# A change to a kernel

A Trainium2 kernel in raw Bass. Each change is traced through the code before it is run; then its result is given, and at the end why.

## The inputs

From the reference program:

~~~python
D_MODEL = 1024
BATCH = 1
SEQ = 2048
DEPTH = 1
HEAD_DIM = 64
MIX_WIDTH = D_MODEL
A_WIDTH = MIX_WIDTH // 4
A_HEADS = A_WIDTH // HEAD_DIM
CHUNK = 128
B_WIDTH = MIX_WIDTH // 2
B_HEADS = B_WIDTH // HEAD_DIM
B_KV_HEADS = B_HEADS // 4
KV_WIDTH = B_KV_HEADS * HEAD_DIM
WINDOW = 128
BLOCK = WINDOW
N_BUCKETS = 32
MAX_DISTANCE = 128
C_WIDTH = MIX_WIDTH - A_WIDTH - B_WIDTH
CONV_WIDTH = 31
IN_WIDTH = 2 * A_WIDTH + B_WIDTH + 2 * KV_WIDTH + 2 * C_WIDTH
N_EXPERTS = 32
N_GROUPS = 4
EXPERTS_PER_GROUP = N_EXPERTS // N_GROUPS
TOP_K = 2
D_EXPERT = D_MODEL // 2
MOE_BLOCK = 128
ALPHA = (2 * DEPTH) ** 0.25
BETA = (8 * DEPTH) ** -0.25
LN_EPS = 1e-5
ADA_SCALE = 0.2
NEG_INF = -1e30
kernel_name = 'hybrid_gmlp_swa_conformer_grouped_moe_encoder'
_drawn_inputs = setup_inputs
def setup_inputs(seed: int = 0) -> dict:
    key = jax.random.key(seed)
    ks = iter(jax.random.split(key, 40))
    def nrm(shape, s=1.0):
        return s * jax.random.normal(next(ks), shape, jnp.float32)
    L = DEPTH
    return {
        'x': nrm((BATCH, SEQ, D_MODEL)),
        'c': nrm((BATCH, D_MODEL)),
        'ada_w': nrm((L, D_MODEL, 6 * D_MODEL), ADA_SCALE * D_MODEL ** -0.5),
        'ada_b': nrm((L, 6 * D_MODEL), 0.02),
        'w_in': nrm((L, D_MODEL, IN_WIDTH), D_MODEL ** -0.5),
        'b_in': nrm((L, IN_WIDTH), 0.02),
        'gmlp_ln_g': 1.0 + nrm((L, A_WIDTH), 0.02),
        'gmlp_ln_b': nrm((L, A_WIDTH), 0.02),
        'gmlp_ws': nrm((L, A_HEADS, CHUNK, CHUNK), CHUNK ** -0.5),
        'gmlp_bs': 1.0 + nrm((L, A_HEADS, CHUNK), 0.02),
        'attn_sink': nrm((L, B_HEADS), 0.5),
        'conv_w': nrm((L, CONV_WIDTH, C_WIDTH), CONV_WIDTH ** -0.5),
        'conv_b': nrm((L, C_WIDTH), 0.02),
        'conv_ln_g': 1.0 + nrm((L, C_WIDTH), 0.02),
        'conv_ln_b': nrm((L, C_WIDTH), 0.02),
        'w_out': nrm((L, MIX_WIDTH, D_MODEL), BETA * MIX_WIDTH ** -0.5),
        'b_out': nrm((L, D_MODEL), 0.02),
        'ln_mix_g': 1.0 + nrm((L, D_MODEL), 0.02),
        'ln_mix_b': nrm((L, D_MODEL), 0.02),
        'w_gate': nrm((L, N_EXPERTS, D_MODEL, D_EXPERT), D_MODEL ** -0.5),
        'w_up': nrm((L, N_EXPERTS, D_MODEL, D_EXPERT), D_MODEL ** -0.5),
        'w_down': nrm((L, N_EXPERTS, D_EXPERT, D_MODEL), BETA * D_EXPERT ** -0.5),
        'ln_ffn_g': 1.0 + nrm((L, D_MODEL), 0.02),
        'ln_ffn_b': nrm((L, D_MODEL), 0.02),
        'rel_bias': nrm((N_BUCKETS, B_HEADS), 0.5),
        'router_w': nrm((D_MODEL, N_EXPERTS), D_MODEL ** -0.5),
        'router_bias': nrm((N_EXPERTS,), 0.01),
    }
def setup_inputs(seed=0):
    import zlib
    import numpy as np
    out = dict(_drawn_inputs(seed))
    spreads = {}
    factors = {'gmlp_ln_g': 3.631,
     'gmlp_ln_b': 4.599,
     'gmlp_bs': 3.406,
     'attn_sink': 8.0,
     'conv_ln_g': 3.731,
     'conv_ln_b': 6.593,
     'ln_ffn_g': 2.827,
     'ln_ffn_b': 2.91}
    for name, (base, spread) in spreads.items():
        noise = np.random.default_rng([zlib.crc32(name.encode()), seed]).standard_normal(out[name].shape)
        drawn = base * np.exp(spread * noise) if base else spread * noise
        out[name] = __import__('jax').numpy.asarray(drawn.astype(out[name].dtype))
    for name, factor in factors.items():
        out[name] = (out[name] * factor).astype(out[name].dtype)
    return out
~~~

## The kernel

This version passes the check below. Parts that the changes do not touch are left out, as marked.

~~~python
import math
from contextlib import ExitStack
import numpy as np
import concourse.bass as bass
from concourse import mybir
ALU = mybir.AluOpType
ACT = mybir.ActivationFunctionType
AX = mybir.AxisListType
F32 = mybir.dt.float32
F32R = mybir.dt.float32r
I32 = mybir.dt.int32
P = 128
# ... lines 13 to 15 left out
DC = D // P
# ... lines 17 to 19 left out
C_W, TAPS = 256, 31
HALO = TAPS // 2
CC = C_W // P
# ... lines 23 to 36 left out
HALF = 512
# ... lines 38 to 44 left out
WORD, N_ALL = range(TABLE_ROWS)
WORD_MAX = 16 * E - 1
# ... lines 47 to 133 left out
GATE, VALUE, SGU_V, SGU_U, KEY, VAL, QUERY = range(7)
CHUNK_KINDS = ((GATE, VALUE), (GATE, VALUE), (SGU_V, SGU_V), (SGU_U, SGU_U), (KEY, VAL), (QUERY, QUERY),
               (QUERY, QUERY))
CHUNK_PAIRS = len(CHUNK_KINDS)
CHUNKS = 2 * CHUNK_PAIRS
PER_HALF = 4 * CHUNK_PAIRS
UNITS = 2 * PER_HALF
MACROS = SEQ // HALF
QPAIRS = B_HEADS // 2
EDGE = 32
SPAN = SEQ // 2
CONV_FIRST = (0, SPAN - EDGE // 2)
CONV_COUNT = (SPAN - EDGE // 2, SPAN + EDGE // 2)
LN_WINDOWS = (((0, 512), (512, 496)), ((0, 352), (352, 344), (696, 344)))
# ... lines 148 to 155 stand in the diff
ADA_AHEAD = 2
WO_AT = 17
WO_ROWS = DC + 1
def unit_of(n):
    h, r = divmod(n, PER_HALF)
    return h, r // 4, r % 4 // 2, r % 2
def kind_of(n):
    _, p, _, side = unit_of(n)
    return CHUNK_KINDS[p][side]
def filled_by(n):
# ... lines 166 to 174 left out
def project_tokens(nc, io, keep):
    with ExitStack() as ctx:
        def sb(name, shape, dt=F32):
            return ctx.enter_context(nc.sbuf_tensor(name, shape, dt))
        def sem(name):
            keep["done_semaphores"].append(nc.alloc_semaphore(name=name))
# ... lines 181 to 185 left out
        x_raw = keep["x_raw"]
# ... lines 187 to 191 left out
        sig = sb("sig", [P, 2, HALF])
        y_win = sb("y_win", [P, CC, EDGE + SPAN + EDGE // 2])
        conv = sb("conv", [P, CC, SPAN + EDGE // 2])
# ... lines 195 to 198 left out
        cat_stage = sb("cat_stage", [P, 2, 2, HALF])
# ... lines 200 to 207 left out
        mod = sb("mod", [P, 2 * DC])
        mod_rows = sb("mod_rows", [P, 2, HALF])
        b_in = sb("b_in_cols", [P, CHUNKS])
        g_ws = sb("g_ws", [P, A_HEADS, P])
        g_bs = sb("g_bs_rows", [P, A_HEADS, P])
        g_gain = sb("g_gain", [P, 2])
        g_shift = sb("g_shift", [P, A_W])
        g_bias = sb("g_bias", [P, 2, P])
        cw = sb("cw", [P, CC, TAPS + 3])
        relb = sb("relb", [N_BUCKETS + 1, B_HEADS])
        onehot = v_nat[0:N_BUCKETS + 1, 0:2, :].rearrange("p a b -> p (a b)")
# ... lines 219 to 224 stand in the diff
                    conv[:, :, :].rearrange("p a b -> p (a b)")[:, 0:2 * D]]
        wo_stage = [x[:, :, :].rearrange("p a b -> p (a b)") for x in (gelu_v, v_nat)]
        wo_stage_hi = gelu_u[:, :, :].rearrange("p a b -> p (a b)")
        gain1 = tmp[:, :, :].rearrange("p a b -> p (a b)")
        ada_late = [x_raw[:, 4 * i:4 * i + 4, :].rearrange("p a b -> p (a b)") for i in range(2)]
        banks = [ctx.enter_context(nc.psum_tensor(f"proj_bank{b}", [P, HALF], F32)) for b in range(8)]
        V_BANKS, MIX_BANKS, VAL_BANK, ADA_BANK = (3, 4), (5, 6), 3, 7
        consts_landed, params_landed = sem("consts_landed"), sem("params_landed")
        ada_landed = [sem(f"ada_landed_{i}") for i in range(ADA_RING)]
        ada_used, ada_copied, ada_summed, mod_ready = (
# ... lines 235 to 246 left out
        x_landed = [sem(f"x_landed_{i}") for i in range(4)]
        x_mod_act, x_mod_dve, x_high, x_low = sem("x_mod_act"), sem("x_mod_dve"), sem("x_high"), sem("x_low")
        w_landed = [sem(f"w_landed_{i}") for i in range(2)]
        w_high, w_low = sem("w_high"), sem("w_low")
        filled, act_emptied, dve_emptied, kq_high = (
            sem("proj_filled"), sem("act_emptied"), sem("dve_emptied"), sem("kq_high"))
# ... lines 253 to 256 left out
        val_filled, val_emptied = sem("val_filled"), sem("val_emptied")
        conv_steps, dve_steps = sem("conv_steps"), sem("dve_steps")
        mean_filled, cen_ready, sq_ready, var_filled, std_ready, norm_ready, silu_ready = (
            sem("mean_filled"), sem("cen_ready"), sem("sq_ready"), sem("var_filled"), sem("std_ready"),
            sem("norm_ready"), sem("yc_silu_ready"))
        cat_high, cat_low = sem("cat_high"), sem("cat_low")
        cat_stored = [sem(f"cat_stored_{i}") for i in range(2)]
        q_bias_ready = sem("q_bias_ready")
        late_cat = [cat_stage[:, 0], cat_stage[:, 1], gelu_v, gelu_u, tmp, sig]
        late_cat_high, late_cat_low, yc_stored = sem("late_cat_high"), sem("late_cat_low"), sem("yc_stored")
# ... lines 267 to 273 stand in the diff
            h, m = divmod(macro, 2)
            return h * (4 + 2 * len(LN_WINDOWS[0])) + 2 * m + c
        def yc_index(h, w, c):
            return ya_index(2 * h + 1, 1) + 1 + 2 * w + c
        N_STAGED = ya_index(3, 1) + 1
        def chunk_of(h, p, side):
            return CHUNKS * h + 2 * p + side
        def next_pair(h, p):
            return (h, p + 1) if p + 1 < CHUNK_PAIRS else (h + 1, 0)
        def y_source(h, c, tap):
            first = EDGE + CONV_FIRST[h] - SPAN * h - HALO + tap
            return y_win[:, c, first:first + CONV_COUNT[h]]
        def conv_cols(h, w):
            a, n = LN_WINDOWS[h][w]
# ... lines 288 to 290 left out
        def _(sp):
# ... lines 292 to 300 left out
            def load_pair(k):
                if k >= 4:
                    sp.wait_ge(x_low, x_at(1, k - 4))
                for macro in range(2):
                    sp.dma_start(raw_x(macro, k), io["xT"][macro, :, HALF * k:HALF * (k + 1)]
                                 ).then_inc(x_landed[k % 4], 16)
            def load_w(h, p, side):
                c = chunk_of(h, p, side)
                if c >= 2:
                    sp.wait_ge(w_low, c - 1)
# ... lines 311 to 317 stand in the diff
                if i < 2:
                    sp.wait_ge(x_low, x_at(0, 4 * i + 3))
                else:
                    sp.wait_ge(late_used, i - 1)
                sp.dma_start(ada_late[i % 2], io["ada_w"][DC + i]).then_inc(late_landed[i % 2], 16)
            def store_cat(index, dst):
                sp.wait_ge(cat_low, index + 1)
                for hl in range(2):
                    sp.dma_start(dst(hl), cat_stage[:, index % 2, hl, 0:dst(hl).shape[-1]] if len(dst(hl).shape) == 2
                                 else cat_stage[:, index % 2, hl, :].rearrange("p (t c) -> p t c", c=P)
                                 ).then_inc(cat_stored[index % 2], 16)
            def store_ya(macro):
                for c in range(2):
                    store_cat(ya_index(macro, c), lambda hl: io["ya"][4 * macro:4 * macro + 4, :, c, hl, :].rearrange(
                        "t p n -> p t n"))
            def store_yc(h, w):
                a, n = LN_WINDOWS[h][w]
                a += CONV_FIRST[h]
                for c in range(CC):
                    store_cat(yc_index(h, w, c), lambda hl: io["yc"][:, c, hl, a:a + n])
            def store_late_yc(w):
                a, n = LN_WINDOWS[1][w]
                a += CONV_FIRST[1]
                for c in range(CC):
                    sp.wait_ge(late_cat_low, CC * w + c + 1)
                    sp.dma_start(io["yc"][:, c, :, a:a + n], late_cat[CC * w + c][:, :, 0:n]).then_inc(yc_stored, 16)
# ... lines 344 to 367 left out
            for n in range(UNITS):
                h, p, m, side = unit_of(n)
                r = n % PER_HALF
# ... lines 371 to 380 left out
                if h == 0 and r in (13, 21):
                    part = 0 if r == 13 else 1
                    sp.wait_ge(rows_ready, part + 1)
                    sp.dma_start(io["mods"][2 * part:2 * part + 2, :].rearrange("a (b n) -> (a b) n", n=HALF),
                                 mod_rows[0:P:32, part, :]).then_inc(rows_stored, 16)
                if h == 0 and r == 20:
                    sp.wait_ge(toe_stored, 16)
                    sp.dma_start(io["toe"].ap(), io["toe_row"].unsqueeze(1).to_broadcast([B_HEADS, P, 4 * P])
                                 ).then_inc(toe_spread, 16)
                if h == 0 and r == 19:
# ... lines 391 to 403 stand in the diff
                    sp.dma_start(keep["x_raw"][:, 0:B_HEADS * BAND // HALF, :].rearrange("p a b -> p (a b)").rearrange(
                        "p (h n) -> p h n", h=B_HEADS),
                        bass.AP(io["toe"], 0, [[4 * P - 1, P], [4 * P * P, B_HEADS], [1, BAND]])
                        ).then_inc(keep["band_landed"], 16)
                    for t in range(2):
                        for slot in range(2):
                            sp.wait_ge(q_stored[slot], 16 * units_up_to(PER_HALF - 1, (QUERY,)))
                        sp.dma_start(keep["q_tile"][:, t].rearrange("p a b c -> p (a b c)").bitcast(F32),
                                     io["q"][t].rearrange("p a b c -> p (a b c)")).then_inc(keep["q_landed"][t], 16)
            store_late_yc(0)
# ... lines 414 to 416 left out
            for slot in range(2):
                sp.wait_ge(cat_stored[slot], 16 * N_STAGED)
                sp.wait_ge(q_stored[slot], 16 * units_up_to(UNITS - 1, (QUERY,)))
# ... lines 420 to 422 left out
        def _(pe):
# ... lines 424 to 440 left out
            def project_first(k):
                for n in (0, 1, 2, 3) if k < DC - 1 else FIRST:
# ... lines 443 to 446 left out
                    if side == 0:
                        pe.wait_ge(x_low, x_at(m, k))
# ... lines 449 to 471 left out
            def project(n):
# ... lines 473 to 480 left out
                for k in range(DC):
                    if p == 0 and side == 0:
                        pe.wait_ge(x_low, DC * macro + k + 1)
# ... lines 484 to 496 left out
            def transpose_sgu(macro):
                pe.wait_ge(act_emptied, units_up_to(PER_HALF * (macro // 2) + 9 + 2 * (macro % 2), EMPTIED_BY_ACT))
# ... lines 499 to 524 left out
            def transpose_val(macro):
                pe.wait_ge(act_emptied, units_up_to(PER_HALF * (macro // 2) + 17 + 2 * (macro % 2), EMPTIED_BY_ACT))
# ... lines 527 to 532 left out
            def conv_mean(h):
                pe.wait_ge(conv_steps, CC * TAPS * (h + 1))
# ... lines 535 to 540 left out
                for w in range(len(LN_WINDOWS[h])):
                    n = LN_WINDOWS[h][w][1]
                    for c in range(CC):
                        last = mm(banks[LN_BANKS[w]][:, 0:n], C["mean_c"], conv[:, c, conv_cols(h, w)],
                                  start=(c == 0), stop=(c == CC - 1))
                    last.then_inc(mean_filled, 1)
            def conv_var(h):
                for w in range(len(LN_WINDOWS[h])):
                    n = LN_WINDOWS[h][w][1]
                    pe.wait_ge(sq_ready, windows_before(h, w) + 1)
                    for c in range(CC):
                        last = mm(banks[LN_BANKS[w]][:, 0:n], C["mean_c"], y_win[:, c, conv_cols(h, w)],
                                  start=(c == 0), stop=(c == CC - 1))
                    last.then_inc(var_filled, 1)
            for n in range(len(FIRST), UNITS):
                project(n)
                h, r = divmod(n, PER_HALF)
# ... lines 558 to 577 left out
        def _(dve):
# ... lines 579 to 596 left out
            def finish_mod(k):
                dve.wait_ge(ada_summed, k + 1)
                stt(mod[:, :].rearrange("p (s k) -> p s k", s=2)[:, :, k], banks[MOD_BANKS[k % 2]][:, 0:2], C_W / 32,
# ... lines 600 to 608 left out
            def modulate_next(k):
                dve.wait_ge(x_landed[k % 4], 32 * (k // 4 + 1))
                dve.wait_ge(mod_ready, k + 1)
                ts(raw_x(1, k), raw_x(1, k), mod[:, DC + k:DC + k + 1], mod[:, k:k + 1], ALU.mult, ALU.add
                   ).then_inc(x_mod_dve, 1)
            def split_x(macro, k):
                dve.wait_ge(x_high, x_at(macro, k))
                low(x_lo[macro % 2][:, k, :], raw_x(macro, k), x_hi[macro % 2][:, k, :].bitcast(F32)
                    ).then_inc(x_low, 1)
# ... lines 618 to 628 left out
                if k + 1 < DC:
                    finish_mod(k + 1)
            dve.wait_ge(ada_used, DC)
            nc.vector.memset(y_win[:, :, 0:EDGE], 0.0).then_inc(dve_steps, steps.one())
            nc.vector.memset(y_win[:, :, EDGE + SPAN:], 0.0).then_inc(dve_steps, steps.one())
            def convolve(h):
                for c in range(CC):
                    for tap in range(TAPS):
                        done = CC * TAPS * h + TAPS * c + tap
                        out = conv[:, c, 0:CONV_COUNT[h]]
                        if tap == 0:
                            after()
                            dve.wait_ge(params_landed, 16 * N_PARAMS)
                            dve.wait_ge(dve_emptied, units_up_to(PER_HALF * h + 4 * c + 3, EMPTIED_BY_DVE))
                            ts(out, y_source(h, c, 0), cw[:, c, 0:1], cw[:, c, TAPS:TAPS + 1], ALU.mult, ALU.add
                               ).then_inc(conv_steps, 1)
                        else:
                            dve.wait_ge(conv_steps, done)
                            stt(out, y_source(h, c, tap), cw[:, c, tap:tap + 1], out, ALU.mult, ALU.add
                                ).then_inc(conv_steps, 1)
                        yield tap
            def normalise_sgu(macro):
                dve.wait_ge(vT_filled, macro + 1)
                for i in range(4):
                    bank = banks[V_BANKS[i // 2]]
                    last = nc.vector.bn_stats(v_stat[:, i, :], bank[:, (i % 2) * A_W:(i % 2 + 1) * A_W])
# ... lines 655 to 674 left out
            def gate_sgu(macro):
                dve.wait_ge(mix_filled, macro + 1)
                dve.wait_ge(act_emptied, units_up_to(PER_HALF * (macro // 2) + 13 + 2 * (macro % 2), EMPTIED_BY_ACT))
# ... lines 678 to 684 left out
                    tt(gelu_u[:, c, :], tmp[:, c, :], gelu_u[:, c, :], ALU.mult).then_inc(ya_ready, 1)
                for c in range(2):
                    index = ya_index(macro, c)
                    dve.wait_ge(cat_high, index + 1)
                    low(cat_stage[:, index % 2, 1, :].bitcast(F32R), gelu_u[:, c, :], cat_stage[:, index % 2, 0, :]
                        ).then_inc(cat_low, 1)
            def centre(h):
                for w in range(len(LN_WINDOWS[h])):
                    n, at = LN_WINDOWS[h][w][1], windows_before(h, w)
                    dve.wait_ge(mean_filled, at + 1)
# ... lines 695 to 702 stand in the diff
                    nc.vector.reciprocal(std[:, cols], std[:, cols]).then_inc(dve_steps, steps.one())
                    after()
                    tt(conv[:, :, cols], conv[:, :, cols], std[:, cols].unsqueeze(1).to_broadcast([P, CC, n]),
                       ALU.mult).then_inc(norm_ready, 1)
            def split_late_yc(w):
                n = LN_WINDOWS[1][w][1]
                for c in range(CC):
                    dve.wait_ge(late_cat_high, CC * w + c + 1)
# ... lines 711 to 718 stand in the diff
                        dve.wait_ge(cat_high, index + 1)
                        low(cat_stage[:, index % 2, 1, 0:n].bitcast(F32R), conv[:, c, conv_cols(h, w)],
                            cat_stage[:, index % 2, 0, 0:n]).then_inc(cat_low, 1)
            for h in range(2):
                taps = convolve(h)
                for r in range(PER_HALF):
                    n = PER_HALF * h + r
                    _, p, m, side = unit_of(n)
                    macro, kind, bank = 2 * h + m, kind_of(n), banks[bank_of(n)]
                    if n == UNITS - 1:
# ... lines 729 to 731 left out
                    bias = b_in[:, chunk:chunk + 1]
                    if kind == VALUE:
                        if h == 1 and p == 0 and m == 0:
                            dve.wait_ge(var_filled, len(LN_WINDOWS[0]))
# ... lines 736 to 740 left out
                        stt(y_win[:, p, at:at + HALF], bank[:, :], bias, sig[:, m, :], ALU.add, ALU.mult
                            ).then_inc(dve_emptied, 1)
                    elif kind == KEY:
                        dve.wait_ge(kq_high, units_up_to(n, (KEY, QUERY)))
                        cols = slice(HALF * macro, HALF * (macro + 1))
                        stt(k_all[:, 1, cols], bank[:, :], bias, k_all[:, 0, cols].bitcast(F32), ALU.add,
                            ALU.subtract).then_inc(dve_emptied, 1)
                    elif kind == QUERY:
                        dve.wait_ge(kq_high, units_up_to(n, (KEY, QUERY)))
                        dve.wait_ge(q_bias_ready, 1)
                        slot = (units_up_to(n, (QUERY,)) - 1) % 2
                        stt(q_stage[:, slot, 1, :].bitcast(F32R), bank[:, :], bias, q_stage[:, slot, 0, :], ALU.add,
# ... lines 753 to 785 left out
                        normalise_sgu(2 * h)
                        next(taps)
                        finish_sgu(2 * h)
                    if r == 12:
                        normalise_sgu(2 * h + 1)
                        next(taps)
                        finish_sgu(2 * h + 1)
                    if r == 13:
                        gate_sgu(2 * h)
                    if r == 15:
# ... lines 796 to 807 stand in the diff
        @block.scalar
        def _(act):
            af = nc.scalar.activation
            act.dma_start(b_in[:, :], io["b_in"]).then_inc(consts_landed, 16)
            act.wait_ge(consts_landed, 16 * N_CONSTS)
            af(ada_sig[:, :], ada_c[:, :], ACT.Sigmoid).then_inc(ada_sig_ready, 1)
            act.wait_ge(toe_filled, 1)
            nc.scalar.mul(toe, banks[4][0:B_HEADS, :], -1.0).then_inc(toe_ready, 1)
            def split_w(h, p, side):
                c = chunk_of(h, p, side)
                act.wait_ge(w_landed[side], 16 * (c // 2 + 1))
                if c >= 2:
                    act.wait_ge(filled, filled_by(PER_HALF * (c - 2 >= CHUNKS) + 4 * ((c - 2) % CHUNKS // 2) + 2 + side))
                if CHUNK_KINDS[p][side] == QUERY:
                    nc.scalar.mul(w_hi[side][:, :, :], w_raw[side][:, :, :], MINUS_SCALE).then_inc(w_high, 1)
                else:
# ... lines 824 to 830 stand in the diff
            split_w(0, 0, 0)
            split_w(0, 0, 1)
            for k in range(DC):
                act.wait_ge(mod_ready, k + 1)
                act.wait_ge(x_landed[k % 4], 32 * (k // 4 + 1))
                af(x_raw[:, k, :], x_raw[:, k, :], ACT.Identity, bias=mod[:, k:k + 1],
                   scale=mod[:, DC + k:DC + k + 1]).then_inc(x_mod_act, 1)
                act.wait_ge(x_mod_act, k + 1)
                split_x(0, k)
                act.wait_ge(x_mod_dve, k + 1)
# ... lines 841 to 847 left out
            def high_ya(macro):
                for c in range(2):
                    index = ya_index(macro, c)
                    act.wait_ge(ya_ready, 2 * macro + c + 1)
                    if index >= 2:
                        act.wait_ge(cat_stored[index % 2], 32 * (index // 2))
                    nc.scalar.copy(cat_stage[:, index % 2, 0, :].bitcast(F32R), gelu_u[:, c, :]).then_inc(cat_high, 1)
            def square(h):
                for w in range(len(LN_WINDOWS[h])):
                    act.wait_ge(cen_ready, windows_before(h, w) + 1)
                    af(y_win[:, :, conv_cols(h, w)], conv[:, :, conv_cols(h, w)], ACT.Square).then_inc(sq_ready, 1)
            def root(h):
                for w in range(len(LN_WINDOWS[h])):
# ... lines 861 to 868 stand in the diff
                    for c in range(CC):
                        last = af(conv[:, c, cols], conv[:, c, cols], ACT.Silu, bias=cw[:, c, TAPS + 2:TAPS + 3],
                                  scale=cw[:, c, TAPS + 1:TAPS + 2])
                    last.then_inc(silu_ready, 1)
                    act.wait_ge(silu_ready, at + 1)
                    for c in range(CC):
                        index = yc_index(h, w, c)
                        act.wait_ge(cat_stored[index % 2], 32 * (index // 2))
                        nc.scalar.copy(cat_stage[:, index % 2, 0, 0:n].bitcast(F32R), conv[:, c, cols]
                                       ).then_inc(cat_high, 1)
            def late_silu(w):
                cols, n, at = conv_cols(1, w), LN_WINDOWS[1][w][1], windows_before(1, w)
                act.wait_ge(norm_ready, at + 1)
                for c in range(CC):
                    last = af(conv[:, c, cols], conv[:, c, cols], ACT.Silu, bias=cw[:, c, TAPS + 2:TAPS + 3],
                              scale=cw[:, c, TAPS + 1:TAPS + 2])
                last.then_inc(silu_ready, 1)
                if w == 0:
                    for slot in range(2):
                        act.wait_ge(cat_stored[slot], 16 * N_STAGED)
                else:
                    act.wait_ge(vT_filled, MACROS)
                    act.wait_ge(cat_low, N_STAGED)
                    act.wait_ge(dve_emptied, units_up_to(PER_HALF + 7, EMPTIED_BY_DVE))
                act.wait_ge(silu_ready, at + 1)
                for c in range(CC):
                    nc.scalar.copy(late_cat[CC * w + c][:, 0, 0:n].bitcast(F32R), conv[:, c, cols]
                                   ).then_inc(late_cat_high, 1)
            for n in range(UNITS):
                h, p, m, side = unit_of(n)
                r = n % PER_HALF
                if n == UNITS - 2:
                    late_silu(0)
                if n == UNITS - 1:
                    late_silu(1)
                    late_silu(2)
                kind, bank, macro = kind_of(n), banks[bank_of(n)], 2 * h + m
                bias = b_in[:, 2 * p + side:2 * p + side + 1]
                if kind == GATE:
                    if n >= 4:
                        act.wait_ge(dve_emptied, units_up_to(n - 3 if p == 1 else n - PER_HALF + 5, EMPTIED_BY_DVE))
                    act.wait_ge(filled, filled_by(n))
                    af(sig[:, m, :], bank[:, :], ACT.Sigmoid, bias=bias).then_inc(act_emptied, 1)
                elif kind == SGU_V:
                    if macro > 0:
                        act.wait_ge(vT_filled, macro)
                    if macro == 2:
                        act.wait_ge(wo_hi_stored, 16 * WO_ROWS)
                        act.wait_ge(wo_lo_stored[0], 16 * (WO_ROWS - WO_ROWS // 2))
                    act.wait_ge(filled, filled_by(n))
                    af(gelu_v[:, side, :], bank[:, :], ACT.Gelu_apprx_tanh, bias=bias).then_inc(act_emptied, 1)
                elif kind == SGU_U:
                    if macro > 0:
                        act.wait_ge(cat_low, ya_index(macro - 1, side) + 1)
                    act.wait_ge(filled, filled_by(n))
                    af(gelu_u[:, side, :], bank[:, :], ACT.Gelu_apprx_tanh, bias=bias).then_inc(act_emptied, 1)
                elif kind == KEY:
                    act.wait_ge(filled, filled_by(n))
                    af(k_all[:, 0, HALF * macro:HALF * (macro + 1)], bank[:, :], ACT.Identity, bias=bias
                       ).then_inc(kq_high, 1)
                elif kind == VAL:
# ... lines 930 to 932 left out
                    af(val_T[:, :], bank[:, :], ACT.Identity, bias=bias).then_inc(act_emptied, 1)
                elif kind == QUERY:
# ... lines 935 to 939 left out
                    af(q_stage[:, at % 2, 0, :].bitcast(F32R), bank[:, :], ACT.Identity, bias=bias
# ... lines 941 to 944 left out
                    k = (n - WO_AT) // 2
                    act.wait_ge(wo_scaled, k + 1)
                    if k > 0:
                        act.wait_ge(wo_hi_stored, 16 * k)
                    nc.scalar.copy(wo_stage_hi.bitcast(F32R) if k < DC else wo_stage_hi, wo_stage[k % 2]
                                   ).then_inc(wo_high, 1)
                if h == 0 and r in (22, 23):
                    for k in range(DC // 2 * (r - 22), DC // 2 * (r - 21)):
                        modulate(2, k)
                if h == 0 and r == 25:
# ... lines 955 to 963 stand in the diff
                    high_ya(2 * h)
                if r == 15:
                    high_ya(2 * h + 1)
                if r == 18:
                    keep_val(2 * h)
                if r == 20:
                    keep_val(2 * h + 1)
                if r == 24:
# ... lines 972 to 979 stand in the diff
            for macro in range(MACROS):
                pool.wait_ge(v_eps_ready, macro + 1)
                ps.tensor_tensor(v_rstd[:, :], v_var[:, :], C["minus_half"].to_broadcast([P, 4]), ALU.pow
                                 ).then_inc(v_rstd_ready, 1)
                if macro == 1:
                    pool.wait_ge(cat_low, ya_index(1, 1) + 1)
                    pool.wait_ge(rows_stored, 16)
                    pool.dma_start(gain1, io["mods"][0:1, :].to_broadcast([P, D])).then_inc(gain_landed, 16)
                    pool.wait_ge(mix_filled, 2)
                    def load_wo(k):
# ... lines 990 to 1003 left out
def attend_tokens(nc, io, keep):
    with ExitStack() as ctx:
        def sb(name, shape, dt=F32):
            return ctx.enter_context(nc.sbuf_tensor(name, shape, dt))
        def sem(name):
            return ctx.enter_context(nc.semaphore(name))
# ... lines 1010 to 1014 left out
        band_bias = keep["x_raw"][:, 0:B_HEADS * BAND // HALF, :].rearrange("p a b -> p (a b)").rearrange(
# ... lines 1016 to 1062 left out
        S = [ctx.enter_context(nc.psum_tensor(f"psum_scores{g}", [P, HALF], F32)) for g in range(2)]
# ... lines 1064 to 1074 left out
        x_landed = [sem(f"x_tile_landed_{i}") for i in range(2)]
# ... lines 1076 to 1111 left out
        def _(sp):
# ... lines 1113 to 1117 left out
            def load_out(t):
# ... lines 1119 to 1126 left out
                sp.dma_start(x_tile[:, t % 2, :], io["x"][t]).then_inc(x_landed[t % 2], 16)
            experts = keep["expert_tiles"]
            def load_first(e, tile, weights, landed, pieces):
# ... lines 1130 to 1132 left out
                for piece in range(pieces):
                    if e > 0:
                        sp.wait_ge(keep[landed][piece], 16 * e)
                    sp.dma_start(expert_piece(tile, piece), io[weights][pieces * e + piece]
                                 ).then_inc(keep[landed][piece], 16)
# ... lines 1138 to 1326 left out
        def _(dve):
# ... lines 1328 to 1359 left out
            def add_bias(t):
                dve.wait_ge(x_landed[t % 2], 16 * (t // 2 + 1))
# ... lines 1362 to 1392 left out
            def modulate(t):
                dve.wait_ge(xn_ready, t + 1)
                if t > 0:
                    dve.wait_ge(h2_stored, 16 * t)
                    dve.wait_ge(h2T_filled, 2 * t)
                tt(h2[:, :], xn[:, :], h2_gain[:, :], ALU.mult).then_inc(h2_steps, 1)
                dve.wait_ge(h2_steps, t + 1)
                tt(h2[:, :], h2[:, :], h2_shift[:, :], ALU.add).then_inc(h2_ready, 1)
# ... lines 1401 to 1604 left out
            for s in range(TILES + 1):
# ... lines 1606 to 1609 left out
                for i in range(QPAIRS):
# ... lines 1611 to 1616 left out
                    if i == 1 and scaled is not None:
                        modulate(scaled)
# ... lines 1619 to 1641 left out
            modulate(LAST - 1)
# ... lines 1643 to 1659 left out
        def _(act):
            af = nc.scalar.activation
# ... lines 1662 to 1669 left out
            def exponentials(t, i):
# ... lines 1671 to 1673 left out
                for g in range(KV_HEADS):
                    h = QPAIRS * g + i
                    act.wait_ge(scores_read, B_HEADS * t + 2 * i + g + 1)
                    af(probs[:, h, 0:n], probs[:, h, 0:n], ACT.Exp, bias=neg_max[:, h:h + 1], scale=-1.0,
                       accum_out=p_sum[:, h:h + 1]).then_inc(exp_ready, 1)
            def normalise(t, pairs):
                n = P * len(blocks_of_tile(t))
                act.wait_ge(p_inv_ready, t + 1)
                for i in pairs:
                    for g in range(KV_HEADS):
                        h = QPAIRS * g + i
                        af(probs[:, h, 0:n], probs[:, h, 0:n], ACT.Copy, scale=p_inv[:, h:h + 1]
                           ).then_inc(probs_ready, 1)
            for s in range(STEPS):
# ... lines 1688 to 1693 left out
                if z is not None:
                    act.wait_ge(sink_arg_ready, z + 1)
                    act.wait_ge(exp_ready, B_HEADS * (z + 1))
                    af(sink_exp[:, :], sink_arg[:, :], ACT.Exp).then_inc(sink_exp_ready, 1)
# ... lines 1698 to 1719 left out
                if out is not None and out < LAST:
# ... lines 1721 to 1724 left out
                    af(xn[:, :], r[:, :], ACT.Identity, bias=r_stat[:, 16:17], scale=r_stat[:, 15:16]
                       ).then_inc(xn_ready, 1)
                if route_of is not None:
# ... lines 1728 to 1730 left out
                    af(sc[:, route_of // 2 % 2, route_of % 2, :], M[:, 0:E], ACT.Exp, scale=-1.0
                       ).then_inc(sc_ready, 1)
            af(sink_exp[:, :], sink_arg[:, :], ACT.Silu)
# ... lines 1734 to 1788 left out
def expert_tiles(nc):
    with ExitStack() as ctx:
        def sb(name, shape, dt=F32):
            return ctx.enter_context(nc.sbuf_tensor(name, shape, dt))
# ... lines 1793 to 1798 left out
def expert_piece(tile, piece):
    return tile[:, PIECE * piece:PIECE * (piece + 1), :].rearrange("p a b -> p (a b)")
def run_experts(nc, io, keep):
    with ExitStack() as ctx:
        def sb(name, shape, dt=F32):
            return ctx.enter_context(nc.sbuf_tensor(name, shape, dt))
        def sem(name):
            return ctx.enter_context(nc.semaphore(name))
# ... lines 1807 to 1854 left out
        def raw_chunk(raw, slot, k):
            return raw[:, bass.ds(slot, 1), k, :].rearrange("p a b -> p (a b)")
        def blocks(engine, but=0):
# ... lines 1858 to 1870 left out
        def _(sp):
# ... lines 1872 to 1875 left out
            def load_gate_up(e):
                for piece in range(DC // PIECE):
                    sp.wait_ge(gu_landed[piece], 16 * e)
                    if e > GU_SLOTS:
                        sp.wait_ge(gu_freed, e - GU_SLOTS + 1)
                    sp.dma_start(expert_piece(gu_raw[:, (e - 1) % GU_SLOTS], piece), io["w_gate_up"][DC // PIECE * e + piece]
                                 ).then_inc(gu_landed[piece], 16)
            def load_down(e):
                for piece in range(EC // PIECE):
                    sp.wait_ge(down_landed[piece], 16 * e)
                    if e > DOWN_SLOTS:
                        sp.wait_ge(down_freed, e - DOWN_SLOTS + 1)
                    sp.dma_start(expert_piece(down_raw[:, e % DOWN_SLOTS], piece), io["w_down"][EC // PIECE * e + piece]
                                 ).then_inc(down_landed[piece], 16)
# ... lines 1890 to 1968 left out
        def _(pe):
# ... lines 1970 to 1993 left out
            def down(j):
                pe.wait_ge(h_turned, j + 1)
                pe.wait_ge(y_ready, j + 1)
                for piece in range(EC // PIECE):
                    pe.wait_ge(down_landed[piece], 16)
# ... lines 1999 to 2011 left out
        def _(act):
            af = nc.scalar.activation
            def copy_gate_up(e, slot, j, chunks):
                for k in chunks:
                    act.wait_ge(gu_landed[k // PIECE], 16 * (e + 1))
                    act.wait_ge(gu_chunk_done, DC * j + (k + 1))
                    nc.scalar.copy(gu_now[:, k, :], raw_chunk(gu_raw, slot, k)).then_inc(gu_by_act, 1)
            def copy_down(e, slot, j):
                for c in DOWN_BY_ACT:
                    act.wait_ge(down_landed[c // PIECE], 16 * (e + 1))
                    act.wait_ge(down_chunk_done, EC * j + (c + 1))
                    nc.scalar.copy(down_now[:, c, :], raw_chunk(down_raw, slot, c)).then_inc(down_by_act, 1)
            def silu(j):
                act.wait_ge(gu_chunk_done, DC * (j + 1))
                if not isinstance(j, int) or j > 0:
                    act.wait_ge(hidden_ready, j)
                af(gate_silu[:, :], GU[:, 0:P], ACT.Silu).then_inc(silu_ready, 1)
# ... lines 2029 to 2035 left out
            def step(j):
                next_first, first, expert, slot = parts_of(table_value(act, WORD, j, 0, WORD_MAX))
                keep_x(j + 1)
                with act.If(next_first > 0):
                    copy_gate_up(expert + 1, slot, j, GU_BY_ACT[:2])
                silu(j)
                with act.If(next_first > 0):
                    copy_gate_up(expert + 1, slot, j, GU_BY_ACT[2:])
# ... lines 2044 to 2051 left out
            def add_up(t):
# ... lines 2053 to 2055 left out
                af(down_raw[:, 0, 2, :], late(t), ACT.Copy, accum_out=sums[:, t:t + 1]).then_inc(sum_ready, 1)
            def negate_mean(t):
                act.wait_ge(sum_ready, t + 1)
                af(minus_mean[:, t:t + 1], sums[:, t:t + 1], ACT.Copy, scale=-1.0 / D).then_inc(mean_ready, 1)
            def square(t):
# ... lines 2061 to 2063 left out
                af(down_raw[:, 0, 3, :], late(t), ACT.Square, bias=minus_mean[:, t:t + 1],
                   accum_out=squares[:, t:t + 1]).then_inc(squares_ready, 1)
            def variance(t):
                act.wait_ge(squares_ready, t + 1)
                af(var_eps[:, t:t + 1], squares[:, t:t + 1], ACT.Identity, bias=C["eps"], scale=1.0 / D
                   ).then_inc(var_ready, 1)
            act.wait_ge(first_list_landed, 16 * QUARTERS)
            af(first_index[:, :], first_list[:, 0:1], ACT.Identity, bias=C["quarter"]).then_inc(first_quartered, 1)
# ... lines 2072 to 2099 left out
        def _(dve):
# ... lines 2101 to 2112 left out
            def copy_gate_up(e, slot, j, chunks):
                for k in chunks:
                    dve.wait_ge(gu_landed[k // PIECE], 16 * (e + 1))
                    dve.wait_ge(gu_chunk_done, DC * j + (k + 1))
                    copy(gu_now[:, k, :], raw_chunk(gu_raw, slot, k)).then_inc(gu_by_dve, 1)
            def copy_down(e, slot, j):
                for c in DOWN_BY_DVE:
                    dve.wait_ge(down_landed[c // PIECE], 16 * (e + 1))
                    dve.wait_ge(down_chunk_done, EC * j + (c + 1))
                    copy(down_now[:, c, :], raw_chunk(down_raw, slot, c)).then_inc(down_by_dve, 1)
# ... lines 2123 to 2146 left out
            def step(j):
                next_first, first, expert, slot = parts_of(table_value(dve, WORD, j, 0, WORD_MAX))
                with dve.If(next_first > 0):
                    copy_gate_up(expert + 1, slot, j, GU_BY_DVE[:2])
                turn_x(j + 1)
                hide(j)
                with dve.If(next_first > 0):
                    copy_gate_up(expert + 1, slot, j, GU_BY_DVE[2:])
# ... lines 2155 to 2195 left out
def build(nc, io):
    with ExitStack() as ctx:
        keep = {
            name: ctx.enter_context(nc.sbuf_tensor(name, shape, dt))
# ... lines 2200 to 2205 left out
        keep["gate_up_landed"] = [ctx.enter_context(nc.semaphore(f"gate_up_landed_{piece}"))
                                  for piece in range(DC // PIECE)]
        keep["down_landed"] = [ctx.enter_context(nc.semaphore(f"down_landed_{piece}"))
                               for piece in range(EC // PIECE)]
        keep["ids_scattered"] = [ctx.enter_context(nc.semaphore(f"ids_scattered_{i}")) for i in range(2)]
        with ExitStack() as mixing:
            keep["k_all"] = mixing.enter_context(nc.sbuf_tensor("k_all", [P, 2, SEQ], F32R))
            keep["v_all"] = mixing.enter_context(nc.sbuf_tensor("v_all", [P, TILES, KV_W], F32))
            keep["x_raw"] = mixing.enter_context(nc.sbuf_tensor("x_raw", [P, DC, HALF], F32))
            keep["q_tile"] = mixing.enter_context(nc.sbuf_tensor("q_tile", [P, 2, QPAIRS, 2, P], F32R))
            keep["band_landed"] = mixing.enter_context(nc.semaphore("band_landed"))
            keep["q_landed"] = [mixing.enter_context(nc.semaphore(f"q_landed_{i}")) for i in range(2)]
# ... lines 2218 to 2220 left out
def kernel(**inputs):
# ... lines 2222 to 2248 left out
    arrays = {
# ... lines 2250 to 2266 left out
        "cw": conv.reshape(TAPS + 3, CC, P).transpose(2, 1, 0),
# ... lines 2268 to 2293 left out
    io["yc"] = nc.dram_tensor("yc_kept", (P, CC, 2, SEQ), F32, kind="Internal").ap()
# ... lines 2295 to 2304 left out
~~~

## The check

Each version is built for the chip and then run in the instruction-level simulator with its race detector on. The run must end, and the outputs must be finite and agree with the reference within bounds. A version can fail by a data race, a semaphore race, a deadlock, NaN or inf, wrong values, a read of memory that it has not written, or a refusal by the build. The simulator fills memory that was never written with NaN and refuses most reads of bytes that still belong to an earlier tile.

## Change 1, to the kernel above

~~~diff
--- before.py
+++ after.py
@@ -148,8 +148,8 @@
 LN_BANKS = (7, 4, 5)
 TAPS_AT = ({4: 4, 5: 4, 6: 4, 7: 4, 8: 4, 9: 4, 10: 3, 11: 4, 12: 2, 13: 3, 14: 4, 15: 3, 16: 4, 17: 4, 18: 2, 19: 3,
             20: 2, 21: 2, 22: 2},
-           {4: 3, 5: 3, 6: 3, 7: 3, 8: 4, 9: 4, 10: 2, 11: 3, 12: 1, 13: 2, 14: 3, 15: 2, 16: 4, 17: 4, 18: 3, 19: 4,
-            20: 3, 21: 4, 22: 4, 23: 3})
+           {5: 3, 6: 3, 7: 3, 8: 4, 9: 4, 10: 3, 11: 4, 12: 2, 13: 2, 14: 4, 15: 2, 16: 4, 17: 4, 18: 4, 19: 4,
+            20: 3, 21: 3, 22: 3, 23: 3})
 ADA_AT = 4
 MOD_BANKS = (5, 6)
 FIRST = (0, 2, 1, 3)
@@ -219,6 +219,9 @@
         toe = v_nat[0:B_HEADS, 2:4, :].rearrange("p a b -> p (a b)")
         ada_rows = gelu_v[:, 0, 0:2 * P]
         x_next = [tmp[:, 0, :], tmp[:, 1, :], gelu_u[:, 0, :], gelu_u[:, 1, :]]
+        x_last = [cat_stage[:, 0, 0, :], cat_stage[:, 0, 1, :], cat_stage[:, 1, 0, :], cat_stage[:, 1, 1, :],
+                  sig[:, 0, :], sig[:, 1, :], x_raw[:, 0, :], x_raw[:, 1, :]]
+        x_last_pieces = [cat_stage[:, 0, :, :], cat_stage[:, 1, :, :], sig[:, :, :], x_raw[:, 0:2, :]]
         ada_ring = [q_stage[:, :, :, :].rearrange("p a b c -> p (a b c)"),
                     cat_stage[:, :, :, :].rearrange("p a b c -> p (a b c)"),
                     y_win[:, :, :].rearrange("p a b -> p (a b)")[:, 0:2 * D],
@@ -267,7 +270,9 @@
         def x_at(macro, k):
             return 2 * k + macro + 1 if macro < 2 else DC * macro + k + 1
         def raw_x(macro, k):
-            return x_next[k % 4] if macro == 1 else x_raw[:, k, :]
+            if macro == 1:
+                return x_next[k % 4]
+            return x_last[k] if macro == 3 else x_raw[:, k, :]
         def windows_before(h, w):
             return sum(len(LN_WINDOWS[i]) for i in range(h)) + w
         def ya_index(macro, c):
@@ -311,7 +316,8 @@
                 sp.dma_start(w_raw[side][:, :, :].rearrange("p a b -> p (a b)"), io["w_in"][2 * p + side]
                              ).then_inc(w_landed[side], 16)
             def load_x(macro, piece):
-                sp.dma_start(x_raw[:, 2 * piece:2 * piece + 2, :].rearrange("p a b -> p (a b)"),
+                dst = x_last_pieces[piece] if macro == 3 else x_raw[:, 2 * piece:2 * piece + 2, :]
+                sp.dma_start(dst.rearrange("p a b -> p (a b)"),
                              io["xT"][macro, :, 2 * HALF * piece:2 * HALF * (piece + 1)]
                              ).then_inc(x_landed[piece], 16)
             def load_late(i):
@@ -391,13 +397,18 @@
                     for piece in range(4):
                         sp.wait_ge(late_used, 2 * DC - 1 + piece // 2)
                         load_x(2, piece)
+                if h == 0 and r == 22:
+                    for slot in range(2):
+                        sp.wait_ge(cat_stored[slot], 16 * (ya_index(1, 1) + 1))
+                    for piece in range(3):
+                        sp.wait_ge(x_landed[piece], 64 + 16)
+                        load_x(3, piece)
                 if h == 0 and r == 27:
-                    for piece in range(4):
-                        sp.wait_ge(x_low, 2 * DC + 2 * (piece + 1))
-                        load_x(3, piece)
-                if h == 1 and r == 1:
-                    for w in range(len(LN_WINDOWS[0])):
-                        store_yc(0, w)
+                    sp.wait_ge(x_low, x_at(2, 1))
+                    sp.wait_ge(x_landed[3], 64 + 16)
+                    load_x(3, 3)
+                if h == 1 and r in (3, 5):
+                    store_yc(0, (r - 3) // 2)
                 if h == 1 and r == 6:
                     sp.wait_ge(toe_spread, 16)
                     sp.wait_ge(x_low, DC * MACROS)
@@ -695,8 +706,8 @@
                     tt(conv[:, :, conv_cols(h, w)], conv[:, :, conv_cols(h, w)],
                        banks[LN_BANKS[w]][:, 0:n].unsqueeze(1).to_broadcast([P, CC, n]), ALU.subtract
                        ).then_inc(cen_ready, 1)
-            def invert(h):
-                for w in range(len(LN_WINDOWS[h])):
+            def invert(h, windows):
+                for w in windows:
                     n, at = LN_WINDOWS[h][w][1], windows_before(h, w)
                     cols = conv_cols(h, w)
                     dve.wait_ge(std_ready, at + 1)
@@ -711,8 +722,8 @@
                     stage = late_cat[CC * w + c]
                     low(stage[:, 1, 0:n].bitcast(F32R), conv[:, c, conv_cols(1, w)], stage[:, 0, 0:n]
                         ).then_inc(late_cat_low, 1)
-            def split_yc(h):
-                for w in range(len(LN_WINDOWS[h])):
+            def split_yc(h, windows):
+                for w in windows:
                     n = LN_WINDOWS[h][w][1]
                     for c in range(CC):
                         index = yc_index(h, w, c)
@@ -796,12 +807,14 @@
                         gate_sgu(2 * h + 1)
                     if r == 24:
                         centre(h)
-                    if r == 27 and h == 0:
-                        invert(h)
+                    if h == 0 and r == 26:
+                        invert(0, (0,))
+                    if h == 1 and r == 1:
+                        invert(0, (1,))
                     if r == 25 and h == 1:
-                        invert(h)
-                    if h == 1 and r == 0:
-                        split_yc(0)
+                        invert(1, range(len(LN_WINDOWS[1])))
+                    if h == 1 and r in (2, 4):
+                        split_yc(0, ((r - 2) // 2,))
                     for _ in range(TAPS_AT[h].get(r, 0) - (1 if r in (10, 12) else 0)):
                         next(taps)
             split_late_yc(2)
@@ -824,7 +837,7 @@
                     nc.scalar.copy(w_hi[side][:, :, :], w_raw[side][:, :, :]).then_inc(w_high, 1)
             def modulate(macro, k):
                 act.wait_ge(x_landed[k // 2], 64 + 16 * (macro - 1))
-                af(x_raw[:, k, :], x_raw[:, k, :], ACT.Identity, bias=mod[:, k:k + 1],
+                af(raw_x(macro, k), raw_x(macro, k), ACT.Identity, bias=mod[:, k:k + 1],
                    scale=mod[:, DC + k:DC + k + 1]).then_inc(x_mod_act, 1)
             def split_x(macro, k):
                 nc.scalar.copy(x_hi[macro % 2][:, k, :], raw_x(macro, k)).then_inc(x_high, 1)
@@ -861,8 +874,8 @@
                     act.wait_ge(var_filled, windows_before(h, w) + 1)
                     af(std[:, conv_cols(h, w)], banks[LN_BANKS[w]][:, 0:LN_WINDOWS[h][w][1]], ACT.Sqrt,
                        bias=C["eps"]).then_inc(std_ready, 1)
-            def silu(h):
-                for w in range(len(LN_WINDOWS[h])):
+            def silu(h, windows):
+                for w in windows:
                     cols, n = conv_cols(h, w), LN_WINDOWS[h][w][1]
                     at = windows_before(h, w)
                     act.wait_ge(norm_ready, at + 1)
@@ -955,9 +968,13 @@
                     act.wait_ge(x_mod_act, BEFORE_X2 + DC)
                     for k in range(DC):
                         split_x(2, k)
+                if h == 0 and r in (24, 26):
+                    for k in range(3 * (r == 26), 3 + 3 * (r == 26)):
+                        modulate(3, k)
                 if h == 0 and r == 27:
                     for k in range(DC):
-                        modulate(3, k)
+                        if k >= 6:
+                            modulate(3, k)
                         act.wait_ge(x_mod_act, BEFORE_X2 + DC + k + 1)
                         split_x(3, k)
                 if r == 13:
@@ -972,8 +989,8 @@
                     square(h)
                 if r == 25:
                     root(h)
-                if h == 1 and r == 0:
-                    silu(0)
+                if h == 1 and r in (1, 3):
+                    silu(0, ((r - 1) // 2,))
         @block.gpsimd
         def _(pool):
             ps = nc.gpsimd
~~~

### Trace

1. Hunks in order.
- `TAPS_AT[1]` is re-spread and starts at r=5.
- `x_last` and `x_last_pieces` put macro 3's raw x in `cat_stage`, `sig` and `x_raw[:, 0:2]`.
- `raw_x` and `load_x` route macro 3 there.
- SP loads pieces 0..2 at r=22 and piece 3 at r=27. `store_yc(0, w)` moves to h=1, r=3 and r=5.
- `invert` and `split_yc` take window lists. DVE calls move to r=26 and to h=1 r=1, 2 and 4.
- ACT `modulate` uses `raw_x`, with calls at r=24, 26 and 27.
- ACT `silu(0, …)` moves to h=1 r=1 and r=3.

2. Tap count. h=1 gives 3+3+3+4+4 = 17 for r=5..9. Adding 3, 4, 2, 2, 4, 2, 4, 4, 4, 4 gives 50 after r=19, and 3+3+3+3 ends at 62 = CC*TAPS. The minus ones at r=10 and 12 are repaid by the explicit `next(taps)` calls. The c=1 tap 0 is index 31 and falls in r=14. The count holds.

3. Does the new convolve start overwrite `conv` too early? Tap 0 of h=1 is at DVE r=5. At r=4 DVE ran `split_yc(0, (1,))`, which waits `cat_high` up to index 7+1 = 8. ACT increments that after its Silu and copy of both channels. So ACT's reads precede the overwrite, and DVE's own reads are followed by `after()` and other waits. The ordering on ACT's side is closed by `dve.wait_ge(cat_high, index + 1)`.

4. Piece indices. `x_last_pieces[0]` is `cat_stage[:, 0]`, holding k=0,1; `[1]` is `cat_stage[:, 1]`, k=2,3; `[2]` is `sig`, k=4,5; `[3]` is `x_raw[:, 0:2]`, k=6,7. These match `x_last`. Each is [P, 2, 512], flattened to 1024 columns, the DRAM slice width. The shapes agree.

5. Are the load destinations free at r=22? `ya_index(1,1)` = 3, so each slot's wait is 16*4 = 64. Slot 0 takes indices 0 and 2, two DMAs each: 4*16 = 64, the full count; slot 1 likewise takes 1 and 3. Stores read after `cat_low`, so `cat_stage` has no pending reader. `sig` was last read by VALUE unit 7. DVE's tap 0 of c=1 waits `dve_emptied` up to unit 7, at r=12 (24+3+4 = 31 taps by r=11). `gate_sgu(1)` at r=15 follows and feeds the `cat_low` behind those stores. The overwrite by DMA is ordered.

6. Piece 3: `x_at(2, 1)` = 18, so DVE's low of macro 2's k=1 has completed, and with it ACT's copy. `x_landed[3]` must hold 80 before the next DMA uses it. `modulate(3,k)` waits 64+32 = 96, reached only by macro 3's load. DMA semaphores never mix two transfers in flight here.

7. `x_mod_act` at r=25 waits BEFORE_X2+8 while three macro 3 increments may already be queued by r=24. All increments come from ACT. The Trainium skill gives ScalarE a strict FIFO, so the first eight are macro 2's. At r=27 the thresholds BEFORE_X2+8+k+1 match k=0..7 across the three batches. No mix-up.

8. Who last reads macro 3's raw x? ACT's `split_x(3, k)` writes `x_hi[1][:, k, :]` at r=27, and DVE's `split_x` then runs `low(x_lo[…], raw_x(macro, k), x_hi…)` after `x_high`, incrementing `x_low` to `x_at(3,k)` = 24+k+1. For k=4 that read is of `sig[:, 0, :]` and gives `x_low` = 29; for k=5, `sig[:, 1, :]` gives 30; for k=0, `cat_stage[:, 0, 0, :]` gives 25. DVE cannot start any of them before ACT's r=27 copies.

9. What holds ACT's next write of `sig[:, 0, :]`? Unit 28 has h=1, p=0, m=0, side=0, kind GATE. Its lines are `act.wait_ge(dve_emptied, units_up_to(n - PER_HALF + 5, …))`, i.e. units to 5, long satisfied; then `act.wait_ge(filled, filled_by(n))`; then `af(sig[:, m, :], …Sigmoid)`. Neither names `x_low`.

10. Does `filled` carry the order? PE's `project(28)` has macro 2 and waits `x_low` for 16+k+1, at most 24. Macro 3's 29 is not required; only unit 30 waits 25..32, and unit 30 comes later. Its weights are chunk 14, side 0. ACT's `split_w` for it waits the fill of unit 24+2+0 = 26, so that split can precede the r=27 x work. PE's bank and weight waits in lines 473 to 480, and DVE's placement of its x and w splits in lines 753 to 785, are left out. No printed line makes unit 28 depend on `x_low` 29.

11. Does ACT's own FIFO help? It does not order DVE's read of `raw_x(3,4)` before the Sigmoid. After its k=7 copy ACT does not wait for DVE's low before the Sigmoid. DVE may lag behind unit 27's emptying and its other work. So `sig[:, 0, :]` has a DVE read and an ACT write with no printed edge. In the passing code the raw data sat in `x_raw`, whose next overwrite, the band load, waits `x_low >= DC * MACROS`.

12. `cat_stage` has the same question. At ACT h=1 r=1, `silu(0, (0,))` waits `norm_ready` 1, which DVE now gives at r=26 through `invert(0, (0,))`. `silu_ready` is ACT's own. Index 4 waits `cat_stored[0]` at 32*2 = 64, already met by the ya stores. Then ACT copies into `cat_stage[:, 0, 0, 0:512]`, the very bytes of `x_last[0]`. Index 5 does the same to `x_last[2]`. None of these waits implies `x_low` 25 or 27, but ACT's `wo_scaled` wait at n=29, ahead of `silu(0, (0,))`, covers those lows. Window 1 differs: its `norm_ready` 2 comes from DVE at h=1 r=1, and its index 6 waits `cat_stored` 96.

13. Deadlock check of the yc chain. ACT r=1 raises `cat_high` to 6, DVE r=2 raises `cat_low` to 6, SP r=3 stores indices 4 and 5, ACT r=3 waits 96 and proceeds, DVE r=4, SP r=5. Each dependence points backward. SP's left-out waits aside, no cycle shows.

14. Weighing: tap counts, load guards and the yc chain close. One reuse does not: the Sigmoid of unit 28 over `sig[:, 0, :]`, against DVE's macro 3 low-part reads. Values may well come out right by timing, but the race detector should report the unordered pair. A left-out wait on `x_low`, or a left-out DVE order placing the x split before something PE needs for unit 28, would be the one escape. Forecast: a data race.

Verdict before the run: it fails with a data race (chance of passing: 32 in 100).

### Result

The version failed with a data race.

~~~text
RaceCondition: Single-core race (core 0)
WRITE(sig) without proper synchronization with prior op READ(sig) which is DVE instruction #209, but this WRITE is only synchronized with DVE instructions through #202.
Prior Instruction I-2595 : DVE TensorTensor wait:S[x_high]>=29 out=[dt.float32r@x_lo_1_set+2048:[[4096, 128], [1, 512]]] in=[dt.float32@sig_set:[[1024, 128], [1, 512]], dt.float32@x_hi_1_set+2048:[[4096, 128], [1, 512]]] op=AluOpType.subtract  update:S[x_low]++1
Current Instruction I-3189 : ACT Activation wait:S[proj_filled]>=29 out=[dt.float32@sig_set:[[1024, 128], [1, 512]]] in=[dt.float32@proj_bank1_set:[[512, 128], [1, 512]], dt.float32@b_in_cols_set:[[14, 128], [1, 1]], 1, 0] func=ActivationFunctionType.Sigmoid  update:S[act_emptied]++1
~~~

## Trying a fix

Step 11 found it, with step 9: the READ is DVE's low for k=4 of macro 3 (`x_high` 29), the WRITE unit 28's Sigmoid (`proj_filled` 29). One ACT wait there for `x_low` 30 also orders the later `cat_stage` copies of step 12.

~~~diff
--- before.py
+++ after.py
@@ -922,4 +922,6 @@
                         act.wait_ge(dve_emptied, units_up_to(n - 3 if p == 1 else n - PER_HALF + 5, EMPTIED_BY_DVE))
                     act.wait_ge(filled, filled_by(n))
+                    if n == PER_HALF:
+                        act.wait_ge(x_low, x_at(3, 5))
                     af(sig[:, m, :], bank[:, :], ACT.Sigmoid, bias=bias).then_inc(act_emptied, 1)
                 elif kind == SGU_V:
~~~

`x_at(3, 5)` is 30, so the lows of k=0 to 5, all those that read `cat_stage` or `sig`, precede unit 28's Sigmoid and ACT's later copies. ACT has already given their `x_high` at r=27, and the failed run reached k=4 before this Sigmoid, so a deadlock is unlikely. The remaining risk is a second fault in the moved `invert`, `silu` or loads, where left-out lines and aliases matter. A pass is likely. Chance of passing: 80 in 100.

The patched version failed with a data race.

~~~text
RaceCondition: Single-core race (core 0)
WRITE(conv) without proper synchronization with prior op READ(conv) which is DVE instruction #226, but this WRITE is only synchronized with DVE instructions through #224.
Prior Instruction I-2632 : DVE TensorTensor wait:S[cat_high]>=7 out=[dt.float32r@cat_stage_set+512:[[2048, 128], [1, 496]]] in=[dt.float32@conv_set+512:[[2080, 128], [1, 496]], dt.float32@cat_stage_set:[[2048, 128], [1, 496]]] op=AluOpType.subtract  update:S[cat_low]++1
[cut]
~~~

### A second try, on top of the first

The first fault is gone: the new message comes later and names other bytes, so this is another fault that it hid. The READ is `split_yc`'s low for index 6 (`cat_high` 7, columns 512 to 1007 of `conv`), now at h=1 r=4. The message is cut before its writer, very likely tap 0 of h=1 at r=5. That tap's `dve_emptied` wait reaches VALUE unit 31 at r=3; in the kernel before the change both windows were split at r=0, before that unit. The lows increment `cat_low`, which tap 0 does not wait for, so step 3 of the trace was wrong to let DVE's program order and `after()` close it. Index 7 has the same gap. One wait for `cat_low` 8 before tap 0 of c=0 covers both channels.

~~~diff
--- before.py
+++ after.py
@@ -652,4 +652,6 @@
                             dve.wait_ge(params_landed, 16 * N_PARAMS)
                             dve.wait_ge(dve_emptied, units_up_to(PER_HALF * h + 4 * c + 3, EMPTIED_BY_DVE))
+                            if h == 1 and c == 0:
+                                dve.wait_ge(cat_low, yc_index(0, 1, 1) + 1)
                             ts(out, y_source(h, c, 0), cw[:, c, 0:1], cw[:, c, TAPS:TAPS + 1], ALU.mult, ALU.add
                                ).then_inc(conv_steps, 1)
~~~

`yc_index(0, 1, 1)` is 7, so tap 0 waits for `cat_low` 8, which DVE's own lows at r=2 and r=4 give; no deadlock follows. ACT's reads of `conv` are already ordered through `cat_high`. Index 8's low comes only at r=13, so no later increment blurs this count. Left to chance are aliases in left-out lines and the late part of h=1, which the change barely touches. A pass is likely. Chance of passing: 83 in 100.

The patched version passed the check.

The run confirms that the two waits together cure both reported races; the patched version was not run on a chip. The change stays, but unit 28's Sigmoid can no longer start before macro 3's lows to k=5 are done. "Index 7 has the same gap" is false: tap 0 of c=1 waits for units to 28+4+3 = 35, emptied at r=7 after that low, so a wait for `cat_low` 7 should do; that is not run. The writer is cut from the message, and the pass shows only that a wait before tap 0 is enough.

## Why change 1 failed

Two rules decide the case. The first is in the Trainium skill's architecture overview: engines run independently, and unsynchronised access to the same memory is a real hazard. ACT's own order therefore says nothing about DVE's second read of the borrowed bytes, and a matmul's `filled` carries only the lows that PE had waited for by then. For unit 28 those are macro 2's, up to `x_low` 24. The wait for 30 orders the write after the reads.

The second rule is inferred from the second message, whose writer is cut: for the check, DVE's program order alone does not count as an order between its own read and its later write. Whether a chip could let that write pass the read is not shown. A wait must cover, directly or through other engines' waits, a count that the read, or a later compute instruction of the same engine, raises, or an explicit drain must stand between them. Before the change a later VALUE unit gave that count to tap 0; with window 1's split moved behind this unit, that count no longer covers the read, and the patch waits for `cat_low`.

On a chip a late DVE read could put sigmoid values into `x_lo`; that is not run.

The trace in hindsight. The forecast was right about the first failure. Steps 8 to 11 decided it, and the message confirms the pair. Step 10 left open PE's lines 473 to 480 and DVE's placement in lines 753 to 785; the message settles that they carry no order to that read.

Step 3 was false on DVE's side. It let `after()`, whose body is not printed, and "other waits" close the reads of `conv` in `split_yc`. Those lows raise `cat_low`, and no printed line of the failing version made DVE wait for it before tap 0 of h=1. The run of the first try showed the gap for index 6, and the patched version, which adds that wait, passes. Step 14's count of one open reuse is therefore one short.

The yc copies over `cat_stage` of step 12 are named by no message: ACT's `wo_scaled` wait at n=29, ahead of `silu(0, (0,))`, already covers the lows that read these bytes. In the patched version the wait for `x_low` 30 at unit 28 comes before `silu(0, (0,))` on ACT and covers 25 and 27.

To carry over. When a load is moved into a borrowed buffer, list every engine that reads or writes the borrowed bytes, and check that the owner's next write waits, directly or through other waits, for the last access of each; here a second reader on DVE was not covered by ACT's own order or by the matmul's `filled`. When a read is moved later, check also that the counts which the next write waits for, on the same engine too, are still raised by that read or after it.
